# Early pass for the first two Strassen-Winograd products of the MLP up-projection, with partial sums kept in DRAM and a prefetched start of the down-projection

A Trainium2 kernel in Tile, reviewed for correctness before it was run.

## The reference

~~~python
import jax, jax.numpy as jnp
from jax import lax
import numpy as np
D_MODEL = 1024
BATCH = 1
SEQ = 2048
DEPTH = 1
D_MIX = 2 * D_MODEL
D_SSD = D_MIX // 2
SSD_HEAD_DIM = 64
SSD_HEADS = D_SSD // SSD_HEAD_DIM
SSD_GROUPS = 2
HEADS_PER_GROUP = SSD_HEADS // SSD_GROUPS
D_STATE = 128
SSD_CONV = 4
CHUNK = 128
D_XBC = D_SSD + 2 * SSD_GROUPS * D_STATE
D_CF = D_MIX - D_SSD
CF_KERNEL = 31
D_FF = 4 * D_MODEL
D_IN_PROJ = D_SSD + D_XBC + SSD_HEADS + 2 * D_CF
EPS = 1e-5
kernel_name = "hymba_style_ssd_conformer_hybrid"
def rmsnorm(x, w):
    xf = x.astype(jnp.float32)
    y = xf * lax.rsqrt(jnp.mean(xf * xf, axis=-1, keepdims=True) + EPS)
    return (y * w.astype(jnp.float32)).astype(x.dtype)
def layernorm(x, w, b):
    xf = x.astype(jnp.float32)
    mu = jnp.mean(xf, axis=-1, keepdims=True)
    var = jnp.mean(jnp.square(xf - mu), axis=-1, keepdims=True)
    y = (xf - mu) * lax.rsqrt(var + EPS)
    return (y * w.astype(jnp.float32) + b.astype(jnp.float32)).astype(x.dtype)
def gated_rmsnorm(y, z, w):
    g = (y * jax.nn.silu(z)).astype(jnp.float32)
    shp = g.shape
    g = g.reshape(shp[:-1] + (SSD_GROUPS, shp[-1] // SSD_GROUPS))
    g = g * lax.rsqrt(jnp.mean(g * g, axis=-1, keepdims=True) + EPS)
    return (g.reshape(shp) * w.astype(jnp.float32)).astype(y.dtype)
def causal_dwconv(u, w, b):
    k = w.shape[0]
    out = lax.conv_general_dilated(
        u, w[:, None, :].astype(u.dtype), window_strides=(1,), padding=[(k - 1, 0)],
        dimension_numbers=("NWC", "WIO", "NWC"), feature_group_count=u.shape[-1])
    return out + b.astype(u.dtype)
def ssd_chunked(xh, dt, a, bm, cm):
    b, s, _, p = xh.shape
    nc = s // CHUNK
    xr = (xh.astype(jnp.float32) * dt[..., None]).reshape(b, nc, CHUNK, SSD_GROUPS, HEADS_PER_GROUP, p)
    la = (dt * a).reshape(b, nc, CHUNK, SSD_GROUPS, HEADS_PER_GROUP)
    la = jnp.moveaxis(la, 2, -1)
    a_cs = jnp.cumsum(la, axis=-1)
    br = bm.astype(jnp.float32).reshape(b, nc, CHUNK, SSD_GROUPS, D_STATE)
    cr = cm.astype(jnp.float32).reshape(b, nc, CHUNK, SSD_GROUPS, D_STATE)
    causal = jnp.tril(jnp.ones((CHUNK, CHUNK), dtype=bool))
    seg = a_cs[..., :, None] - a_cs[..., None, :]
    decay = jnp.exp(jnp.where(causal, seg, -jnp.inf))
    cb = jnp.einsum("bclgn,bcsgn->bcgls", cr, br)
    y_diag = jnp.einsum("bcgls,bcghls,bcsghp->bclghp", cb, decay, xr)
    decay_st = jnp.exp(a_cs[..., -1:] - a_cs)
    states = jnp.einsum("bclgn,bcghl,bclghp->bcghpn", br, decay_st, xr)
    chunk_decay = jnp.exp(a_cs[..., -1])
    def step(hstate, inp):
        st, dc = inp
        return hstate * dc[..., None, None] + st, hstate
    h0 = jnp.zeros((b, SSD_GROUPS, HEADS_PER_GROUP, p, D_STATE), jnp.float32)
    _, prev = lax.scan(step, h0, (jnp.moveaxis(states, 1, 0), jnp.moveaxis(chunk_decay, 1, 0)))
    prev = jnp.moveaxis(prev, 0, 1)
    y_off = jnp.einsum("bclgn,bcghpn,bcghl->bclghp", cr, prev, jnp.exp(a_cs))
    return (y_diag + y_off).reshape(b, s, SSD_HEADS, p)
def hybrid_mixer(h, w_in, conv_ssd_w, conv_ssd_b, dt_bias, a_log, d_skip, ssd_norm_w,
                 conv_cf_w, conv_cf_b, cf_ln_w, cf_ln_b, w_out):
    b, s, _ = h.shape
    proj = h @ w_in.astype(h.dtype)
    i1 = D_SSD
    i2 = i1 + D_XBC
    i3 = i2 + SSD_HEADS
    i4 = i3 + D_CF
    z, xbc, dt_raw, glu_a, glu_b = jnp.split(proj, [i1, i2, i3, i4], axis=-1)
    xbc = jax.nn.silu(causal_dwconv(xbc, conv_ssd_w, conv_ssd_b))
    xs, bm, cm = jnp.split(xbc, [D_SSD, D_SSD + SSD_GROUPS * D_STATE], axis=-1)
    dt = jax.nn.softplus(dt_raw.astype(jnp.float32) + dt_bias.astype(jnp.float32))
    a = -jnp.exp(a_log.astype(jnp.float32))
    xh = xs.reshape(b, s, SSD_HEADS, SSD_HEAD_DIM)
    bm = bm.reshape(b, s, SSD_GROUPS, D_STATE)
    cm = cm.reshape(b, s, SSD_GROUPS, D_STATE)
    y = ssd_chunked(xh, dt, a, bm, cm) + d_skip.astype(jnp.float32)[:, None] * xh.astype(jnp.float32)
    y = gated_rmsnorm(y.reshape(b, s, D_SSD).astype(h.dtype), z, ssd_norm_w)
    u = glu_a * jax.nn.sigmoid(glu_b)
    u = causal_dwconv(u, conv_cf_w, conv_cf_b)
    u = jax.nn.silu(layernorm(u, cf_ln_w, cf_ln_b))
    return jnp.concatenate([y, u], axis=-1) @ w_out.astype(h.dtype)
def setup_inputs(seed: int = 0) -> dict:
    key = jax.random.key(seed)
    ks = jax.random.split(key, 24)
    nrm = lambda k, shp, sc: jax.random.normal(k, shp, jnp.float32) * sc
    L = DEPTH
    x = jax.random.normal(ks[0], (BATCH, SEQ, D_MODEL), jnp.float32)
    c = jax.random.normal(ks[1], (BATCH, D_MODEL), jnp.float32)
    w_ada = nrm(ks[2], (L, D_MODEL, 6 * D_MODEL), D_MODEL ** -0.5)
    b_ada = nrm(ks[3], (L, 6 * D_MODEL), 0.02)
    norm_mix_w = 1.0 + nrm(ks[4], (L, D_MODEL), 0.02)
    w_in = nrm(ks[5], (L, D_MODEL, D_IN_PROJ), D_MODEL ** -0.5)
    conv_ssd_w = nrm(ks[6], (L, SSD_CONV, D_XBC), SSD_CONV ** -0.5)
    conv_ssd_b = nrm(ks[7], (L, D_XBC), 0.02)
    dt0 = jnp.exp(jax.random.uniform(ks[8], (L, SSD_HEADS), jnp.float32,
                                     np.log(1e-3).astype(np.float32), np.log(1e-1).astype(np.float32)))
    dt_bias = dt0 + jnp.log(-jnp.expm1(-dt0))
    a_log = jnp.log(jax.random.uniform(ks[9], (L, SSD_HEADS), jnp.float32, 1.0, 16.0))
    d_skip = 1.0 + nrm(ks[10], (L, SSD_HEADS), 0.1)
    ssd_norm_w = 1.0 + nrm(ks[11], (L, D_SSD), 0.02)
    conv_cf_w = nrm(ks[12], (L, CF_KERNEL, D_CF), CF_KERNEL ** -0.5)
    conv_cf_b = nrm(ks[13], (L, D_CF), 0.02)
    cf_ln_w = 1.0 + nrm(ks[14], (L, D_CF), 0.02)
    cf_ln_b = nrm(ks[15], (L, D_CF), 0.02)
    w_out = nrm(ks[16], (L, D_MIX, D_MODEL), D_MIX ** -0.5)
    norm_mlp_w = 1.0 + nrm(ks[17], (L, D_MODEL), 0.02)
    w_mlp1 = nrm(ks[18], (L, D_MODEL, D_FF), D_MODEL ** -0.5)
    w_mlp2 = nrm(ks[19], (L, D_FF, D_MODEL), D_FF ** -0.5)
    norm_final_w = 1.0 + nrm(ks[20], (D_MODEL,), 0.02)
    return {"x": x, "c": c, "w_ada": w_ada, "b_ada": b_ada, "norm_mix_w": norm_mix_w,
            "w_in": w_in, "conv_ssd_w": conv_ssd_w, "conv_ssd_b": conv_ssd_b,
            "dt_bias": dt_bias, "a_log": a_log, "d_skip": d_skip, "ssd_norm_w": ssd_norm_w,
            "conv_cf_w": conv_cf_w, "conv_cf_b": conv_cf_b, "cf_ln_w": cf_ln_w, "cf_ln_b": cf_ln_b,
            "w_out": w_out, "norm_mlp_w": norm_mlp_w, "w_mlp1": w_mlp1, "w_mlp2": w_mlp2,
            "norm_final_w": norm_final_w}
def reference(x, c, w_ada, b_ada, norm_mix_w, w_in, conv_ssd_w, conv_ssd_b, dt_bias, a_log,
              d_skip, ssd_norm_w, conv_cf_w, conv_cf_b, cf_ln_w, cf_ln_b, w_out,
              norm_mlp_w, w_mlp1, w_mlp2, norm_final_w):
    c_act = jax.nn.silu(c)
    for l in range(DEPTH):
        mod = (c_act @ w_ada[l].astype(c.dtype) + b_ada[l].astype(c.dtype))[:, None, :]
        sh_mix, sc_mix, g_mix, sh_mlp, sc_mlp, g_mlp = jnp.split(mod, 6, axis=-1)
        h = rmsnorm(x, norm_mix_w[l]) * (1.0 + sc_mix) + sh_mix
        x = x + g_mix * hybrid_mixer(h, w_in[l], conv_ssd_w[l], conv_ssd_b[l], dt_bias[l], a_log[l],
                                     d_skip[l], ssd_norm_w[l], conv_cf_w[l], conv_cf_b[l],
                                     cf_ln_w[l], cf_ln_b[l], w_out[l])
        h = rmsnorm(x, norm_mlp_w[l]) * (1.0 + sc_mlp) + sh_mlp
        x = x + g_mlp * (jnp.square(jax.nn.relu(h @ w_mlp1[l].astype(h.dtype))) @ w_mlp2[l].astype(h.dtype))
    return rmsnorm(x, norm_final_w)
_first_inputs = setup_inputs
def setup_inputs(seed=0):
    import zlib
    import numpy as np
    out = dict(_first_inputs(seed))
    spreads = {}
    factors = {'norm_mix_w': 5.158,
     'conv_ssd_b': 7.232,
     'd_skip': 3.806,
     'ssd_norm_w': 7.338,
     'conv_cf_b': 8.0,
     'cf_ln_w': 8.0,
     'cf_ln_b': 8.0,
     'norm_mlp_w': 3.947,
     'norm_final_w': 2.896}
    for name, (base, spread) in spreads.items():
        noise = np.random.default_rng([zlib.crc32(name.encode()), seed]).standard_normal(out[name].shape)
        drawn = base * np.exp(spread * noise) if base else spread * noise
        out[name] = __import__('jax').numpy.asarray(drawn.astype(out[name].dtype))
    for name, factor in factors.items():
        out[name] = (out[name] * factor).astype(out[name].dtype)
    return out
_narrow_inputs = setup_inputs
def setup_inputs(seed=0):
    out = dict(_narrow_inputs(seed))
    wider = {'d_skip': 12.0,
     'ssd_norm_w': 3.61,
     'cf_ln_w': 4.82,
     'cf_ln_b': 4.62,
     'norm_mlp_w': 3.16,
     'norm_final_w': 3.36}
    for name, times in wider.items():
        mean = out[name].mean()
        out[name] = (mean + times * (out[name] - mean)).astype(out[name].dtype)
    return out
_drawn_inputs = setup_inputs
def setup_inputs(seed=0):
    import zlib
    import numpy as np
    out = dict(_drawn_inputs(seed))
    spreads = {}
    factors = {'d_skip': 8.0}
    for name, (base, spread) in spreads.items():
        noise = np.random.default_rng([zlib.crc32(name.encode()), seed]).standard_normal(out[name].shape)
        drawn = base * np.exp(spread * noise) if base else spread * noise
        out[name] = __import__('jax').numpy.asarray(drawn.astype(out[name].dtype))
    for name, factor in factors.items():
        out[name] = (out[name] * factor).astype(out[name].dtype)
    return out
~~~

## The kernel before

This version passed the check below.

Parts that the change does not touch are left out, as marked.

~~~python
from contextlib import ExitStack, contextmanager
import concourse.bass as bass
import concourse.tile as tile
from concourse import mybir
from concourse.masks import make_identity, make_upper_triangular
from concourse._compat import with_exitstack
F32 = mybir.dt.float32
F32R = mybir.dt.float32r
AF = mybir.ActivationFunctionType
ALU = mybir.AluOpType
MULT, ADD, SUB, MAX, MIN = ALU.mult, ALU.add, ALU.subtract, ALU.max, ALU.min
P = 128
S = 2048
D = 1024
KT = D // P
HALF = 1024
Q = 512
CH = 128
H = 16
DS = 128
TAPS = 31
EPS = 1e-5
HP = 16
C_C = 0
C_BADA = 8
C_NMIX = C_BADA + 48
C_NMLP = C_NMIX + 8
C_SNW = C_NMLP + 8
C_LNW = C_SNW + 8
C_LNB = C_LNW + 8
C_CFB = C_LNB + 8
C_D = C_CFB + 8
C_SB = C_D + 8
C_SW = C_SB + 12
C_CFW = C_SW + 48
C_DTB = C_CFW + 8 * TAPS
C_AL = C_DTB + 16
C_NF = C_AL + 16
NV = C_NF + 8
@with_exitstack
def tile_layer(ctx, tc, x, w_ada, w_mod, vecs, w_in, w_dt, w_out, w1, w2, out):
    nc = tc.nc
    V, A, G, T = nc.vector, nc.scalar, nc.gpsimd, nc.tensor
    def pool(name, bufs, **kw):
        return ctx.enter_context(tc.tile_pool(name=name, bufs=bufs, **kw))
# ... lines 46 to 55 left out
    def t_turn(tag, n, shape, dt=F32):
        i = turns.get(tag, 0)
        turns[tag] = i + 1
        return cp.tile(shape, dt, tag=f"{tag}{i % n}", name=nm(f"{tag}{i % n}_"))
    class Deal:
        def __init__(self, *ids):
            self.ids, self.n = ids, 0
        def __call__(self, dt=F32):
            self.n += 1
            i = self.ids[(self.n - 1) % len(self.ids)]
            return cp.tile([P, D], dt, tag=f"big{i}", name=nm(f"big{i}_"))
    def r2(t):
        return t.rearrange("p (a b) -> p a b", a=2)
    def t_tp(shape=None):
        t = t_turn("tp", 8, [P, D])
        return t if shape is None else t.rearrange("p (a b) -> p a b", a=shape)
    def t_at(tag, dt=F32):
        return cp.tile([P, D], dt, tag=tag, name=nm(f"{tag}_"))
    def t_sp(n=Q):
        return t_turn("sp", 3, [P, Q])[:, :n]
    def t_cu(shape):
        v = t_turn("cu", 2, [P, 2 * (HP + Q)])
        a, b = shape[1:]
        return v[:, : a * b].rearrange("p (a b) -> p a b", a=a)
    def t_ca(n=Q):
        return t_turn("ca", 5, [P, HP + Q])[:, :n]
    def t_cc():
        i = turns.get("cc", 0)
        turns["cc"] = i + 1
        tag = ("up0", "up1", "state")[i % 3]
        return cp.tile([P, Q], F32, tag=tag, name=nm(f"{tag}_"))
    def t_st(tag):
        return t_turn(tag, 2, [P, 4])
    def t_mm():
        return mm.tile([P, Q], F32, tag="mm", name=nm("mm"))
    def t_sm():
        return sm.tile([P, Q], F32, tag="sm", name=nm("sm"))
    def t_bm():
        return bm.tile([P, Q], F32, tag="bm", name=nm("bm"))
    def t_cp(shape, name, dt=F32):
        return cp.tile(shape, dt, tag=name, name=name)
    def t_dr(shape, name):
        return dp.tile(shape, F32, tag=name, name=name)
    @contextmanager
    def later(off=1000000):
        a = tc.cur_priority
        tc.cur_priority = a + off
        yield
        tc.cur_priority = a + 1
    @contextmanager
    def urgent():
        a = tc.cur_priority
        tc.cur_priority = 0
        yield
        tc.cur_priority = a + 1
    def f(ap):
# ... lines 112 to 114 left out
    tri = t_cp([P, P], "tri")
    make_upper_triangular(nc, tri, val=1.0, diag=True)
    ones = t_cp([P, P], "ones")
    G.memset(ones, 1.0)
    eps = t_cp([P, 1], "eps")
    G.memset(eps, EPS)
    vec = t_cp([P, NV], "vec")
    nc.sync.dma_start(vec, vecs)
    def col(base, j=0):
        return vec[:, base + j : base + j + 1]
    cs = t_cp([P, KT], "cs")
    A.activation(cs, vec[:, C_C : C_C + KT], AF.Silu)
    def ada_vec(i, half, dst):
        c0 = i * D + half * Q
        tmp = []
        def sums():
            acc = t_cu([P, 2, Q])[:, 0, :]
            tmp.append(acc)
            for k in range(KT):
                wt = t_ca()
                nc.gpsimd.dma_start(wt, w_ada[k * P : (k + 1) * P, c0 : c0 + Q])
                if k == 0:
                    V.tensor_scalar(acc, wt, cs[:, :1], None, MULT)
                else:
                    V.scalar_tensor_tensor(acc, wt, cs[:, k : k + 1], acc, MULT, ADD)
        def total():
            ps = t_sm()
            for j in range(4):
                T.matmul(ps[:, j : j + 1], lhsT=tmp[0][:, j * P : (j + 1) * P], rhs=ones[:, :1], start=True, stop=True)
            h = slice(half * 4, half * 4 + 4)
            V.tensor_tensor(dst[:, h], ps[:, :4], vec[:, C_BADA + c0 // P : C_BADA + c0 // P + 4], ADD)
        return sums, total
    def scale_of(dst, base, j=0, n=KT):
        d = dst[:, j : j + n]
        V.scalar_tensor_tensor(d, d, 1.0, vec[:, base + j : base + j + n], ADD, MULT)
    def rsqrt(src, n, dst, tmp_a, tmp_b):
        A.activation(tmp_a, src, AF.Sqrt, bias=eps, scale=1.0 / n)
        V.tensor_scalar(tmp_b, src, 1.0 / n, EPS, MULT, ADD)
        V.reciprocal(dst, tmp_a)
# ... lines 154 to 156 left out
        V.tensor_tensor(dst, dst, tmp_a, MULT)
    def chan_rsqrt(sq, n, nt=4, ps_tile=None, pre=""):
        ps_tile = ps_tile or t_sm
        return bcast(rsqrt_rows(sq, n, nt, ps_tile, pre), nt, ps_tile)
# ... lines 161 to 167 left out
    def bcast(rs, nt=4, ps_tile=t_sm):
# ... lines 169 to 171 left out
        return ps
    def lead_rs(xs, sq):
        for k in range(KT):
            sq_add(sq, xs[k], k == 0)
        return rsqrt_rows(sq, D)
    def lead_h(src, k, dst):
        h = r2(dst)
        tmp = t_sp()
        A.activation(tmp, src, AF.Identity, scale=g_mix[:, k : k + 1], bias=s_mix[:, k : k + 1])
        A.activation(h[:, 0, :], tmp, AF.Copy)
        V.tensor_tensor(h[:, 1, :], tmp, f(h[:, 0, :]), SUB)
        return h
    def sq_add(sq, src, first):
        o = sq if first else t_sp()
        A.activation(o, src, AF.Square)
        if not first:
            V.tensor_tensor(sq, sq, o, ADD)
    def t_sq():
        return t_turn("sq", 1, [P, Q])
    pend = []
    def nop():
# ... lines 193 to 196 left out
    def norm_x(q, g, res):
        tmp = {}
        def load():
            res.extend(load_x(q))
            tmp["sq"] = t_sq()
            for k in range(KT):
# ... lines 203 to 205 left out
        def scale():
            rs = bcast(tmp["rs"])
            for k in range(KT):
                V.scalar_tensor_tensor(res[k], res[k], g[:, k : k + 1], rs, MULT, MULT)
        return [load, rows, scale]
    def norm_h(src, sh, dst):
        h = r2(dst)
        A.activation(h[:, 0, :], src, AF.Identity, bias=sh)
        V.scalar_tensor_tensor(h[:, 1, :], src, sh, f(h[:, 0, :]), ADD, SUB)
        return h
    def t_wr():
        return t_turn("wr", 3, [P, D])
    def split_w(src, dst=None):
        raw = t_wr()
        nc.sync.dma_start(raw, src)
        hi, lo = dst or (t_turn("wh", 2, [P, D], F32R), t_turn("wl", 2, [P, D], F32R))
        with urgent():
            A.activation(hi, raw, AF.Copy)
            V.tensor_tensor(lo, raw, f(hi), SUB)
        return hi, lo
    def block_mm(ps, whl, acts, ks=range(KT)):
        hi, lo = whl
        for k in ks:
            a = acts[k]
            c = slice(k * P, (k + 1) * P)
            T.matmul(ps, lhsT=hi[:, c], rhs=a[:, 0, :], start=(k == 0), stop=False)
            T.matmul(ps, lhsT=hi[:, c], rhs=a[:, 1, :], start=False, stop=False)
            T.matmul(ps, lhsT=lo[:, c], rhs=a[:, 0, :], start=False, stop=(k == KT - 1))
    u_d = [t_dr([P, 2, HP + S // 2], f"u_d{t}") for t in range(KT)]
    v_d = [t_dr([P, KT, 4, 2, P], f"v_d{h}") for h in range(2)]
    m_d = [t_dr([P, 2 * KT, Q], f"m_d{q}") for q in range(4)]
    x2_d = [[t_dr([P, D], f"x2_d{h}_{t}") for t in range(KT)] for h in range(2)]
    hid_d = [[t_dr([P, D], f"hid_d{h}_{t}") for t in range(32)] for h in range(2)]
    ac_d = [t_dr([P, P], f"ac_d{h}") for h in range(2)]
    def load_x(q):
        res = []
        for j in range(4):
            t = t_tp(2)
            nc.sync.dma_start(t, x[q, :, 2 * j : 2 * j + 2, :])
            res += [t[:, 0, :], t[:, 1, :]]
        return res
    g_mix = t_cp([P, KT], "g_mix")
    s_mix = t_cp([P, KT], "s_mix")
    x0 = load_x(0)
    sq1 = t_cu([P, 2, Q])[:, 0, :]
    dt_raw = t_turn("up", 2, [P, HP + Q])[:, :P].rearrange("p (k h) -> p k h", h=H)
    nc.sync.dma_start(dt_raw, w_dt)
    dt_w = t_cp([P, KT, 2 * H], "dt_w", F32R)
    A.activation(dt_w[:, :, :H], dt_raw, AF.Copy)
    V.tensor_tensor(dt_w[:, :, H:], dt_raw, f(dt_w[:, :, :H]), SUB)
    stk = t_cp([2 * H, H], "stk")
    V.tensor_tensor(stk, ident[: 2 * H, :H], ident[: 2 * H, H : 2 * H], ADD)
    def dt_mm(ps, acts, ks):
        for k in ks:
            a = acts[k]
            T.matmul(ps[: 2 * H], lhsT=dt_w[:, k, :], rhs=a[:, 0, :], start=(k == 0), stop=False)
            T.matmul(ps[: 2 * H], lhsT=dt_w[:, k, :], rhs=a[:, 1, :], start=False, stop=(k == KT - 1))
    a_neg = t_cp([P, H], "a_neg")
    A.activation(a_neg, vec[:, C_AL : C_AL + H], AF.Exp)
    V.tensor_scalar(a_neg, a_neg, -1.0, None, MULT)
    state = t_cp([P, 2, Q], "state")
    V.memset(state, 0.0)
    halo = t_cp([P, 12, 3], "halo")
    G.memset(halo, 0.0)
    zpad = t_cp([P, 2, HP], "zpad")
    G.memset(zpad, 0.0)
    for t in range(KT):
        nc.gpsimd.dma_start(u_d[t][:, :, :HP], zpad)
    hsum = t_cp([P, KT, 16], "hsum")
    cw3 = vec[:, C_CFW : C_CFW + KT * TAPS].rearrange("p (t k) -> p t k", k=TAPS)
    G.tensor_copy(hsum[:, :, 0:1], cw3[:, :, 0:1])
    cw4 = cw3[:, :, 1:TAPS].rearrange("p t (i two) -> p t i two", two=2)
    V.tensor_tensor(hsum[:, :, 1:16], cw4[:, :, :, 0], cw4[:, :, :, 1], ADD)
    def conv_cf(half, t):
        L = Q
        u = t_cu([P, 2, HP + L])
        nc.gpsimd.dma_start(u, u_d[t][:, :, half * L : half * L + HP + L])
        x0, x1 = u[:, 0, :], u[:, 1, :]
        def w(k):
            return col(C_CFW, t * TAPS + k)
        s = t_ca(HP + L)
        V.tensor_tensor(s, x0, x1, ADD)
        a = t_ca()
        A.activation(a, x0[:, HP : HP + L], AF.Copy, scale=w(30))
        b = t_ca(L + 1)
        A.activation(b, x1[:, HP - 1 : HP + L], AF.Copy, scale=w(29))
        c = t_ca()
        A.activation(c, s[:, HP : HP + L], AF.Identity, scale=hsum[:, t, 15:16], bias=col(C_CFB, t))
        for i in range(1, 16):
            V.scalar_tensor_tensor(a, x0[:, HP - i : HP - i + L], w(30 - 2 * i), a, MULT, ADD)
            if i < 15:
                V.scalar_tensor_tensor(b, x1[:, HP - 1 - i : HP - i + L], w(29 - 2 * i), b, MULT, ADD)
            V.scalar_tensor_tensor(c, s[:, HP - i : HP - i + L], hsum[:, t, 15 - i : 16 - i], c, MULT, ADD)
        V.tensor_tensor(c, c, b[:, 1 : L + 1], SUB)
        V.tensor_tensor(c, c, a, SUB)
        V.scalar_tensor_tensor(a, a, col(C_CFB, t), b[:, 0:L], ADD, ADD)
        nc.gpsimd.dma_start(v_d[half][:, t, :, 0, :], a.rearrange("p (i n) -> p i n", n=P))
        nc.gpsimd.dma_start(v_d[half][:, t, :, 1, :], c.rearrange("p (i n) -> p i n", n=P))
    def ln_cf(q, i):
        W = 256
        ts = slice(i * W, (i + 1) * W)
        vs = []
        for j in range(2):
            v = t_cu([P, 4, W])
            nc.gpsimd.dma_start(v, v_d[q // 2][:, 4 * j : 4 * j + 4, (q % 2) * 2 + i].rearrange("p k two n -> p k (two n)"))
            vs.append(v)
        yield
        sa = t_ca().rearrange("p (j w) -> p j w", w=W)
        V.tensor_tensor(sa, vs[0][:, 0:2, :], vs[0][:, 2:4, :], ADD)
        V.tensor_tensor(sa, sa, vs[1][:, 0:2, :], ADD)
        V.tensor_tensor(sa, sa, vs[1][:, 2:4, :], ADD)
        V.tensor_tensor(sa[:, 0, :], sa[:, 0, :], sa[:, 1, :], ADD)
        yield
        ps = t_bm()
        T.matmul(ps[:, :W], lhsT=ones, rhs=sa[:, 0, :], start=True, stop=True)
        mu = sa[:, 1, :]
        A.activation(mu, ps[:, :W], AF.Copy, scale=1.0 / D)
        for j in range(2):
            V.tensor_tensor(vs[j], vs[j], mu[:, None, :].to_broadcast([P, 4, W]), SUB)
        sq = t_ca().rearrange("p (j w) -> p j w", w=W)
        for j in range(4):
            o = sq if j == 0 else t_bm().rearrange("p (j w) -> p j w", w=W)
            A.activation(o, vs[j // 2][:, (j % 2) * 2 : (j % 2) * 2 + 2, :], AF.Square)
            if j:
                V.tensor_tensor(sq, sq, o, ADD)
        V.tensor_tensor(sq[:, 0, :], sq[:, 0, :], sq[:, 1, :], ADD)
        yield
        yield
        rs = chan_rsqrt(sq[:, 0, :], D, 2, t_bm, "l")
        for j in range(2):
            V.tensor_tensor(vs[j], vs[j], rs[:, :W].unsqueeze(1).to_broadcast([P, 4, W]), MULT)
            for k in range(4):
                A.activation(vs[j][:, k, :], vs[j][:, k, :], AF.Silu, scale=col(C_LNW, 4 * j + k), bias=col(C_LNB, 4 * j + k))
            nc.gpsimd.dma_start(m_d[q][:, KT + 4 * j : KT + 4 * j + 4, ts], vs[j])
    def ln_steps(half):
        for qq in range(2):
            for i in range(2):
                yield from ln_cf(half * 2 + qq, i)
    def rest_of_ada():
        st = [ada_vec(2 + i, half, dst) for i, dst in enumerate(mods) for half in range(2)]
        def step(n):
            if n:
                st[n - 1][1]()
            if n < 8:
                st[n][0]()
            else:
                scale_of(g_mlp, C_NMLP)
        return [lambda n=n: step(n) for n in range(9)]
    mods = [t_cp([P, KT], n) for n in ("gate1", "s_mlp", "g_mlp", "gate2")]
    gate1, s_mlp, g_mlp, gate2 = mods
    ln = [ln_steps(0), ln_steps(1)]
    ada = rest_of_ada()
    def ln_step(half):
        next(ln[half], None)
    def ids(*ranges):
        return Deal(*(i for a, n in ranges for i in range(a, a + n)))
    def plan_of(m0, m1, b, t2, t3, t4):
        slots = [i for r in (b, t2, t3, t4) for a, n in r for i in range(a, a + n)]
        return [ids(*m0), ids(*m1), ids(*b), ids(*t2), ids(*t3), ids(*t4), Deal(*slots[0:8:2], *slots[1:8:2], *slots[8:]),
                [f"big{i}" for i in slots[-2:]]]
    plan = [
        plan_of([(0, 16)], [(16, 8), (0, 8)], [(8, 8)], [(24, 4)], [(16, 8)], [(0, 8)]),
        plan_of([(16, 12), (0, 4)], [(4, 8), (16, 8)], [(24, 4), (0, 4)], [(12, 4)], [(4, 8)], [(16, 8)]),
    ]
    def mix_prep(q, n, deal):
        k = n if q % 2 else (n + KT) % (2 * KT)
        r = t_wr().rearrange("p (a b) -> p a b", a=2)
        nc.sync.dma_start(r, m_d[q][:, k : k + 2, :])
        res = []
        for i in range(2):
            m = r2(deal(F32R))
            src, hi, lo = r[:, i, :], m[:, 0, :], m[:, 1, :]
            if k >= KT:
                src = src.rearrange("p (j two n) -> p j n two", j=2, two=2)
                hi, lo = (o.rearrange("p (j n two) -> p j n two", j=2, two=2) for o in (hi, lo))
            A.activation(hi, src, AF.Copy)
            V.tensor_tensor(lo, src, f(hi), SUB)
            res.append(m)
        return res
    d_hq = [Deal(*range(8)), Deal(*range(8, 16))]
# ... lines 386 to 388 left out
    for half in range(2):
        pre = {}
        if half == 0:
            hq0, held = [], {}
            pre = {b: [t_mm()] for b in W0}
            pre["dt"] = [t_bm()]
            wts = []
            for sg in range(4):
                wts.append([d_wm().rearrange("p (a b) -> p a b", a=2) for _ in range(4)])
                for j in range(4):
                    nc.sync.dma_start(wts[sg][j], w_mod[sg, j])
                held[W0[sg]] = split_w(w_in[W0[sg]], (d_bx(F32R), d_bx(F32R)))
            x1 = load_x(1)
            accs, PE_STAGES = {}, (0,)
            def mod_sum(sg):
                if sg in PE_STAGES:
                    return
                acc = accs[sg] = t_ca()
                for k in range(KT):
                    wt = wts[sg][k // 2][:, k % 2, :]
                    if k == 0:
                        V.tensor_scalar(acc, wt, cs[:, :1], None, MULT)
                    else:
                        V.scalar_tensor_tensor(acc, wt, cs[:, k : k + 1], acc, MULT, ADD)
            def mod_row(sg, ps, js):
                for k in (k for j in js for k in (2 * j, 2 * j + 1)):
                    T.matmul(ps[:1], lhsT=cs[:, k : k + 1], rhs=wts[sg][k // 2][:, k % 2, :], start=(k == 0), stop=(k == KT - 1))
            for sg in range(4):
                if sg in PE_STAGES:
# ... lines 418 to 422 left out
                    row = t_ca()[:1]
                    A.activation(row, ps[:1], AF.Copy)
                if sg == 0:
                    rs0 = bcast(rs0)
                ps = t_sm()
                for j in range(4):
                    c = slice(j * P, (j + 1) * P)
                    if sg in PE_STAGES:
                        T.matmul(ps[:, j : j + 1], lhsT=row[:, c], rhs=ones[:1, :1], start=True, stop=True)
                    else:
                        T.matmul(ps[:, j : j + 1], lhsT=accs[sg][:, c], rhs=ones[:, :1], start=True, stop=True)
# ... lines 434 to 485 left out
        NH = 8 * H
# ... lines 487 to 556 left out
        def ssd_chunk(g, c, bc, xs):
# ... lines 558 to 562 left out
            E = t_tp(8)
# ... lines 564 to 606 left out
            for j in range(4):
                xv = xs[j][:, l0 : l0 + CH]
                V.scalar_tensor_tensor(xv, xv, col(C_D, g * 4 + j), ps4[:, j * P : (j + 1) * P], MULT, ADD)
        def gate_mul(j, qq, xs, acc, ps):
            v = xs[j][:, qq * Q : (qq + 1) * Q]
            z = t_sp()
            A.activation(z, ps, AF.Silu)
            V.tensor_tensor(v, v, z, MULT)
            sq_add(acc[qq], v, j == 0)
        def gate_norm(g, qq, xs, acc):
            tmp, md = {}, m_d[half * 2 + qq]
            def rows():
# ... lines 619 to 692 left out
        with later():
            for t in range(KT):
                conv_cf(half, t)
    def mix_q(q, acts, x2, side, whl=None):
        qs = slice((q % 2) * Q, (q % 2) * Q + Q)
        sq = t_turn("ga", 2, [P, Q])
# ... lines 699 to 702 left out
        for mg in (0, 4):
            pss = {}
            for pos in range(2):
                for m in range(mg, mg + 4):
# ... lines 707 to 710 left out
                    for k in range(KT):
                        a = acts[pos * KT + k]
                        c = slice(k * P, (k + 1) * P)
                        T.matmul(ps, lhsT=hi[:, c], rhs=a[:, 0, :], start=(pos + k == 0), stop=False)
                        T.matmul(ps, lhsT=hi[:, c], rhs=a[:, 1, :], start=False, stop=False)
                        T.matmul(ps, lhsT=lo[:, c], rhs=a[:, 0, :], start=False, stop=(pos == 1 and k == KT - 1))
                    if pos == 1:
                        xm = x2[m][:, qs]
# ... lines 719 to 721 left out
                    if n < 16:
                        whl = split_w(ws[n])
                    side(n - 1)
        return sq
    x2s = [[], []]
    def load_x2(half, qq):
        x2 = x2s[half]
        if not x2:
            x2 += [t_at(f"tp{m}") for m in range(KT)]
        for m in range(KT):
            nc.sync.dma_start(x2[m][:, qq * Q : (qq + 1) * Q], x[half * 2 + qq, :, m, :])
    KP = KT // 2
    def split(src, hi, lo):
        A.activation(hi, src, AF.Copy)
        V.tensor_tensor(lo, src, f(hi), SUB)
    def split_x(src, deal):
        t = r2(deal(F32R))
        split(src, t[:, 0, :], t[:, 1, :])
        return t
    def mix(half, m0):
        x2 = x2s[half]
        d_m1, d_b, d_t2, d_t3, d_t4 = plan[half][1:6]
        hx = {b: [None] * KP for b in ("b11", "b21", "b22", "t1", "t2", "t3", "t4")}
        tmp = {}
        qs = [slice(qq * Q, (qq + 1) * Q) for qq in range(2)]
        def rows(qq, sq):
            tmp["rs"] = rsqrt_rows(sq, D)
        def spread():
            tmp["b"] = t_sq()
            A.activation(tmp["b"], bcast(tmp["rs"]), AF.Copy)
        def normed(k, qq):
            t = x2[k][:, qs[qq]]
            V.scalar_tensor_tensor(t, t, g_mlp[:, k : k + 1], tmp["b"], MULT, MULT)
            A.activation(t, t, AF.Identity, bias=s_mlp[:, k : k + 1])
            return t
        def first(kp):
            for j, b in enumerate(("b11", "b21")):
                hx[b][kp] = split_x(normed(2 * kp + j, 0), d_b)
        m1 = []
        def side(n):
            tick()
            if half == 0:
                ln_step(0)
            if n in (6, 7, 8, 9, 12, 13, 14, 15):
                m1.extend(mix_prep(half * 2 + 1, len(m1), d_m1))
        def keep(q):
            for m in range(KT):
                nc.gpsimd.dma_start(x2_d[half][m][:, qs[q]], x2[m][:, qs[q]])
        sq = mix_q(half * 2, m0, x2, side)
        keep(0)
        pend.extend([nop, lambda sq=sq: rows(0, sq), nop, spread] + [lambda kp=kp: first(kp) for kp in range(KP)])
        sq = mix_q(half * 2 + 1, m1, x2, lambda n: tick())
        tick(len(pend))
        keep(1)
        prep = w1_prep(plan[half][7])
        ws = [next(prep), next(prep)]
        def second():
            rows(1, sq)
            yield
            spread()
            h = lambda k, qq: x2[k][:, qs[qq]]
            for kp in range(KP):
                j0, j1 = 2 * kp, 2 * kp + 1
                normed(j0, 1)
                normed(j1, 1)
                V.tensor_tensor(h(j0, 0), h(j0, 1), h(j0, 0), SUB)
                t2 = t_sp()
                V.tensor_tensor(t2, h(j1, 1), h(j0, 0), ADD)
                hx["t2"][kp] = split_x(t2, d_t2)
                V.tensor_tensor(h(j1, 0), h(j1, 0), t2, SUB)
            yield
            for kp in range(KP):
                j0, j1 = 2 * kp, 2 * kp + 1
                V.tensor_tensor(h(j0, 1), h(j0, 1), h(j1, 1), ADD)
                hx["t3"][kp] = split_x(h(j0, 1), d_t3)
            yield
            for b, j, qq, d in (("t1", 0, 0, d_t3), ("t4", 1, 0, d_t4), ("b22", 1, 1, d_t4)):
                for kp in range(KP):
                    hx[b][kp] = split_x(h(2 * kp + j, qq), d)
                yield
        return hx, ws, prep, second()
    SEQ = (("a11", "b11"), ("a12", "b21"), ("s2", "t2"), ("s3", "t3"), ("s1", "t1"), ("a22", "t4"), ("s4", "b22"))
    NU = 16
    WC0 = ("wh0", "wl0", "wh1", "wl1", "wh0", "wl0", "wh1")
    WC = ("tp2", "tp3", "tp4", "wl1", "wh0", "wl0", "wh1")
    def w1_prep(sums0):
        def load(i):
            t = t_wr()
            nc.sync.dma_start(t, w1[i])
            return r2(t)
        x, y = load(0), load(1)
        for mp in range(NU):
            src = dict(a11=x[:, 1, :], a22=x[:, 0, :], a12=y[:, 1, :])
            for n in range(7):
                if n == 2:
                    s, u = (r2(t_at(t)) for t in (("tp0", "tp1") if mp else sums0))
                    with urgent():
                        V.tensor_tensor(s, y[:, 0:1, :].to_broadcast([P, 2, Q]), x, SUB)
                        V.tensor_tensor(u[:, 0, :], x[:, 1, :], s[:, 0, :], SUB)
                        V.tensor_tensor(u[:, 1, :], y[:, 1, :], u[:, 0, :], SUB)
                    src.update(s1=s[:, 0, :], s3=s[:, 1, :], s2=u[:, 0, :], s4=u[:, 1, :])
                    if mp + 1 < NU:
                        x1 = load(2 * mp + 2)
                t = r2(t_at((WC if mp else WC0)[n], F32R))
                with urgent():
                    split(src[SEQ[n][0]], t[:, 0, :], t[:, 1, :])
                if n == 6 and mp + 1 < NU:
                    x, y = x1, load(2 * mp + 3)
                yield t
    def up(half, hx, ws, prep, second):
        late = []
        for mp in range(NU):
            b1, b2, b3 = t_mm(), None, None
            c, outs = {}, []
            def act(i, l, src):
                if not outs:
                    outs.extend(t_at(f"tp{5 + (2 * mp + i) % 3}") for i in range(2))
                o = outs[i][:, l * Q : (l + 1) * Q]
                A.activation(o, src, AF.Relu)
                A.activation(o, o, AF.Square)
            def add(i, l, ps, other):
                t = t_sp()
                V.tensor_tensor(t, ps, other, ADD)
                if mp or n == 5:
                    act(i, l, t)
                else:
                    late.append(lambda: act(i, l, t))
            def copy(ps):
                t = t_cc()
                A.activation(t, ps, AF.Copy)
                return t
            for n, (_, b) in enumerate(SEQ):
                if n == 1:
                    b3 = t_mm()
                if n == 3:
                    b2 = t_mm()
                ps = (b1, b3, b1, b2, b1, b2, b1)[n]
                t = ws.pop(0)
                new = n in (0, 1, 3)
                for kp in range(KP):
                    x = hx[b][kp]
                    k = slice(kp * P, (kp + 1) * P)
                    T.matmul(ps, lhsT=t[:, 0, k], rhs=x[:, 0, :], start=new and kp == 0, stop=False, skip_group_check=True)
                    T.matmul(ps, lhsT=t[:, 0, k], rhs=x[:, 1, :], start=False, stop=False, skip_group_check=True)
                    T.matmul(ps, lhsT=t[:, 1, k], rhs=x[:, 0, :], start=False, stop=kp == KP - 1, skip_group_check=True)
                if n == 0:
                    c["p1"] = copy(b1)
                elif n == 1:
                    if mp:
                        add(0, 0, b3, c["p1"])
                elif n == 2:
                    c["u"] = copy(b1)
                elif n == 3:
                    c["p7"] = copy(b2)
                elif n == 4:
                    add(1, 1, b1, c["p7"])
                elif n == 5:
                    if mp == 0:
                        next(second)
                        late.append(lambda: add(0, 0, b3, c["p1"]))
                        for a in late:
                            a()
                    add(1, 0, b2, c["u"])
                else:
                    act(0, 1, b1)
                if mp == 0 and n < 5:
                    next(second)
                for _ in range((1, 1, 1, 1, 1, 3, 2)[n] if mp == 0 else 1):
                    if (t := next(prep, None)) is not None:
                        ws.append(t)
            for i in range(2):
                nc.gpsimd.dma_start(hid_d[half][2 * mp + i], outs[i])
    FB = 8
    NFB = 32 // FB
    def down(half):
        nxt = []
        acc = [t_at(f"tp{m}") for m in range(KT)]
        if half == 0:
            x2s[1].extend(acc)
        for m in range(KT):
            nc.sync.dma_start(acc[m], x2_d[half][m])
        hid = {}
        ring = plan[half][6]
        def load(kt):
            r = t_wr()
            nc.gpsimd.dma_start(r, hid_d[half][kt])
            hi, lo = (ring(F32R) for _ in range(2))
            split(r, hi, lo)
            hid[kt] = hi, lo
        def mms(ps, whl, kb, qq, ks):
            for k in ks:
                hi, lo = (t[:, qq * Q : (qq + 1) * Q] for t in hid[kb * FB + k])
                c = slice(k * P, (k + 1) * P)
                T.matmul(ps, lhsT=whl[0][:, c], rhs=hi, start=(k == 0), stop=False)
                T.matmul(ps, lhsT=whl[0][:, c], rhs=lo, start=False, stop=False)
                T.matmul(ps, lhsT=whl[1][:, c], rhs=hi, start=False, stop=(k == FB - 1))
        def evac(ps, m, qq):
            a = acc[m][:, qq * Q : (qq + 1) * Q]
            V.scalar_tensor_tensor(a, ps, gate2[:, m : m + 1], a, MULT, ADD)
        def final(qq, sq):
            tmp = {}
            tsl = slice(qq * Q, (qq + 1) * Q)
            def rows():
                tmp["rs"] = rsqrt_rows(sq, D)
            def spread():
                tmp["b"] = bcast(tmp["rs"])
                four(0)
            def four(m0):
                for m in range(m0, m0 + 4):
                    a = acc[m][:, tsl]
                    V.scalar_tensor_tensor(a, a, col(C_NF, m), tmp["b"], MULT, MULT)
                    nc.sync.dma_start(out[m * P : (m + 1) * P, (half * 2 + qq) * Q : (half * 2 + qq + 1) * Q], a)
            return [nop, rows, nop, spread, lambda: four(4)]
        for kt in range(FB):
            load(kt)
        for kb in range(NFB):
            if kb < NFB - 1:
                for m in range(KT):
                    whl = split_w(w2[kb, m])
                    pss = [t_mm(), t_mm()]
                    for ks in (range(5), range(5, FB)):
                        for qq in range(2):
                            mms(pss[qq], whl, kb, qq, ks)
                    for qq in range(2):
                        evac(pss[qq], m, qq)
                    if m < 6:
                        load((kb + 1) * FB + m)
                    if m == KT - 1:
                        load((kb + 1) * FB + 6)
                        load((kb + 1) * FB + 7)
                    if half == 0:
                        ln_step(1)
                continue
            for qq in range(2):
                sq = t_turn("ga", 2, [P, Q])
                tsl = slice(qq * Q, (qq + 1) * Q)
                for m in range(KT):
                    whl = split_w(w2[kb, m])
                    ps = t_mm()
                    mms(ps, whl, kb, qq, range(FB))
                    evac(ps, m, qq)
                    sq_add(sq, acc[m][:, tsl], m == 0)
                    tick()
                    if half == 0 and m % 2:
                        nxt += mix_prep(2, len(nxt), plan[1][0])
                pend.extend(final(qq, sq))
                if half == 0:
                    pend.append(lambda qq=qq: load_x2(1, qq))
        return nxt
    def prep4():
        for _ in range(2):
            m0.extend(mix_prep(0, len(m0), plan[0][0]))
    tick(2)
    pend[0:0] = [prep4]
    pend[3:3] = [prep4]
    for qq in range(2):
        load_x2(0, qq)
    up(0, *mix(0, m0))
    m0 = down(0)
    up(1, *mix(1, m0))
    down(1)
    tick(len(pend))
TC = {'auto_bufs': True}
OS = (D, S)
_INS = ["x", "w_ada", "w_mod", "vecs", "w_in", "w_dt", "w_out", "w1", "w2"]
def _layout(i):
    import numpy as np
    a = {k: np.asarray(v) for k, v in i.items()}
    def cols(v):
        return v.reshape(-1, P).T
    def taps(w, n):
        return w.reshape(w.shape[0], n, P).transpose(2, 1, 0).reshape(P, -1)
    def rep(v):
        return np.broadcast_to(v.reshape(1, -1), (P, v.size))
    vecs = np.concatenate(
        [
            cols(a["c"][0]), cols(a["b_ada"][0]), cols(a["norm_mix_w"][0]), cols(a["norm_mlp_w"][0]),
            cols(a["ssd_norm_w"][0]), cols(a["cf_ln_w"][0]), cols(a["cf_ln_b"][0]), cols(a["conv_cf_b"][0]),
            cols(np.repeat(a["d_skip"][0], 64)), cols(a["conv_ssd_b"][0]), taps(a["conv_ssd_w"][0], 12),
# ... lines 1001 to 1007 left out
    wcat = np.concatenate([w[:, :2560], w[:, 2576:]], axis=1)
    b1 = a["w_mlp1"][0].reshape(4, 2, P, 16, 2, P).transpose(3, 4, 1, 2, 0, 5).reshape(16, 2, 2, P, Q)
    w1 = np.stack([b1[:, 1, 1], b1[:, 0, 0], b1[:, 1, 0], b1[:, 0, 1]], axis=1)
    w1 = w1.reshape(16, 2, 2, P, Q).transpose(0, 1, 3, 2, 4)
    return {
        "x": a["x"][0].reshape(4, Q, KT, P).transpose(0, 3, 2, 1),
# ... lines 1014 to 1018 left out
        "w_out": a["w_out"][0].reshape(2, KT, P, KT, P).transpose(3, 0, 2, 1, 4).reshape(KT, 2, P, D),
        "w1": w1.reshape(32, P, D),
        "w2": a["w_mlp2"][0].reshape(4, KT, P, KT, P).transpose(0, 3, 2, 1, 4).reshape(4, KT, P, D),
    }
def kernel(**inputs):
    import numpy as np
    import concourse.bacc as bacc
    from concourse.bass_utils import run_bass_kernel_spmd
    nc = bacc.Bacc("TRN2", target_bir_lowering=False, num_devices=1, dynamic_dma_scratch_size=4096)
    lay = _layout(inputs)
    arrays, args = {}, []
    for name in _INS:
        v = np.ascontiguousarray(lay[name])
        arrays[f"in_{name}_dram"] = v
        args.append(nc.dram_tensor(f"in_{name}_dram", v.shape, mybir.dt.from_np(v.dtype), kind="ExternalInput").ap())
    args.append(nc.dram_tensor("out_0_dram", OS, F32, kind="ExternalOutput").ap())
    with tile.TileContext(nc, **TC) as tc:
        tile_layer(tc, *args)
    r = run_bass_kernel_spmd(nc, [arrays], core_ids=[0])
    return np.ascontiguousarray(r.results[0]["out_0_dram"].T).reshape(1, S, D)
~~~

## The change

For the first eight row-pair blocks, products A11·B11 and A12·B21 run in an `early` phase while the vector and scalar engines still form the T operands in `second()`. P1 is saved to `p1_d` and added back later, and the finished C11 quadrant goes straight to `hid_d`. The last `up` block also preloads the first eight hidden tiles and the first `w2` tile, so that `down` starts without a bubble. A fourth rotating slot, `cc`, makes room for the reloaded P1.

~~~diff
--- before.py
+++ after.py
@@ -81,9 +81,9 @@
         return t_turn("ca", 5, [P, HP + Q])[:, :n]
     def t_cc():
         i = turns.get("cc", 0)
         turns["cc"] = i + 1
-        tag = ("up0", "up1", "state")[i % 3]
+        tag = ("up0", "up1", "state", "cc")[i % 4]
         return cp.tile([P, Q], F32, tag=tag, name=nm(f"{tag}_"))
     def t_st(tag):
         return t_turn(tag, 2, [P, 4])
     def t_mm():
@@ -235,8 +235,9 @@
     v_d = [t_dr([P, KT, 4, 2, P], f"v_d{h}") for h in range(2)]
     m_d = [t_dr([P, 2 * KT, Q], f"m_d{q}") for q in range(4)]
     x2_d = [[t_dr([P, D], f"x2_d{h}_{t}") for t in range(KT)] for h in range(2)]
     hid_d = [[t_dr([P, D], f"hid_d{h}_{t}") for t in range(32)] for h in range(2)]
+    p1_d = [[t_dr([P, Q], f"p1_d{h}_{e}") for e in range(8)] for h in range(2)]
     ac_d = [t_dr([P, P], f"ac_d{h}") for h in range(2)]
     def load_x(q):
         res = []
         for j in range(4):
@@ -361,9 +362,9 @@
         return Deal(*(i for a, n in ranges for i in range(a, a + n)))
     def plan_of(m0, m1, b, t2, t3, t4):
         slots = [i for r in (b, t2, t3, t4) for a, n in r for i in range(a, a + n)]
         return [ids(*m0), ids(*m1), ids(*b), ids(*t2), ids(*t3), ids(*t4), Deal(*slots[0:8:2], *slots[1:8:2], *slots[8:]),
-                [f"big{i}" for i in slots[-2:]]]
+                [f"big{i}" for i in slots[-2:]], [f"big{i}" for i in slots[-4:-2]]]
     plan = [
         plan_of([(0, 16)], [(16, 8), (0, 8)], [(8, 8)], [(24, 4)], [(16, 8)], [(0, 8)]),
         plan_of([(16, 12), (0, 4)], [(4, 8), (16, 8)], [(24, 4), (0, 4)], [(12, 4)], [(4, 8)], [(16, 8)]),
     ]
@@ -772,14 +773,14 @@
         pend.extend([nop, lambda sq=sq: rows(0, sq), nop, spread] + [lambda kp=kp: first(kp) for kp in range(KP)])
         sq = mix_q(half * 2 + 1, m1, x2, lambda n: tick())
         tick(len(pend))
         keep(1)
-        prep = w1_prep(plan[half][7])
-        ws = [next(prep), next(prep)]
         def second():
+            yield
             rows(1, sq)
             yield
             spread()
+            yield
             h = lambda k, qq: x2[k][:, qs[qq]]
             for kp in range(KP):
                 j0, j1 = 2 * kp, 2 * kp + 1
                 normed(j0, 1)
@@ -788,51 +789,100 @@
                 t2 = t_sp()
                 V.tensor_tensor(t2, h(j1, 1), h(j0, 0), ADD)
                 hx["t2"][kp] = split_x(t2, d_t2)
                 V.tensor_tensor(h(j1, 0), h(j1, 0), t2, SUB)
-            yield
-            for kp in range(KP):
-                j0, j1 = 2 * kp, 2 * kp + 1
                 V.tensor_tensor(h(j0, 1), h(j0, 1), h(j1, 1), ADD)
-                hx["t3"][kp] = split_x(h(j0, 1), d_t3)
-            yield
-            for b, j, qq, d in (("t1", 0, 0, d_t3), ("t4", 1, 0, d_t4), ("b22", 1, 1, d_t4)):
+                yield
+            for b, j, qq, d in (("t3", 0, 1, d_t3), ("t1", 0, 0, d_t3), ("t4", 1, 0, d_t4), ("b22", 1, 1, d_t4)):
                 for kp in range(KP):
                     hx[b][kp] = split_x(h(2 * kp + j, qq), d)
-                yield
-        return hx, ws, prep, second()
+                    if kp % 2:
+                        yield
+        return hx, second()
     SEQ = (("a11", "b11"), ("a12", "b21"), ("s2", "t2"), ("s3", "t3"), ("s1", "t1"), ("a22", "t4"), ("s4", "b22"))
     NU = 16
-    WC0 = ("wh0", "wl0", "wh1", "wl1", "wh0", "wl0", "wh1")
+    NE = 8
+    WC0 = (None, None, "wh0", "wl0", "wh1", "wl1", "wh0")
     WC = ("tp2", "tp3", "tp4", "wl1", "wh0", "wl0", "wh1")
+    def t_raw(src, tag=None):
+        t = t_at(tag) if tag else t_wr()
+        nc.sync.dma_start(t, src)
+        return t
     def w1_prep(sums0):
-        def load(i):
-            t = t_wr()
-            nc.sync.dma_start(t, w1[i])
-            return r2(t)
-        x, y = load(0), load(1)
+        x, y = r2(t_raw(w1[0])), r2(t_raw(w1[1]))
         for mp in range(NU):
             src = dict(a11=x[:, 1, :], a22=x[:, 0, :], a12=y[:, 1, :])
-            for n in range(7):
+            for n in range(2 if mp < NE else 0, 7):
                 if n == 2:
                     s, u = (r2(t_at(t)) for t in (("tp0", "tp1") if mp else sums0))
-                    with urgent():
-                        V.tensor_tensor(s, y[:, 0:1, :].to_broadcast([P, 2, Q]), x, SUB)
-                        V.tensor_tensor(u[:, 0, :], x[:, 1, :], s[:, 0, :], SUB)
-                        V.tensor_tensor(u[:, 1, :], y[:, 1, :], u[:, 0, :], SUB)
+                    V.tensor_tensor(s, y[:, 0:1, :].to_broadcast([P, 2, Q]), x, SUB)
+                    V.tensor_tensor(u[:, 0, :], x[:, 1, :], s[:, 0, :], SUB)
+                    V.tensor_tensor(u[:, 1, :], y[:, 1, :], u[:, 0, :], SUB)
                     src.update(s1=s[:, 0, :], s3=s[:, 1, :], s2=u[:, 0, :], s4=u[:, 1, :])
                     if mp + 1 < NU:
-                        x1 = load(2 * mp + 2)
+                        x1 = r2(t_raw(w1[2 * mp + 2]))
                 t = r2(t_at((WC if mp else WC0)[n], F32R))
                 with urgent():
                     split(src[SEQ[n][0]], t[:, 0, :], t[:, 1, :])
                 if n == 6 and mp + 1 < NU:
-                    x, y = x1, load(2 * mp + 3)
+                    x, y = x1, r2(t_raw(w1[2 * mp + 3]))
                 yield t
-    def up(half, hx, ws, prep, second):
+    def product(ps, t, xs, new):
+        for kp in range(KP):
+            k = slice(kp * P, (kp + 1) * P)
+            hi, lo = t
+            T.matmul(ps, lhsT=hi[:, k], rhs=xs[kp][:, 0, :], start=new and kp == 0, stop=False, skip_group_check=True)
+            T.matmul(ps, lhsT=hi[:, k], rhs=xs[kp][:, 1, :], start=False, stop=False, skip_group_check=True)
+            T.matmul(ps, lhsT=lo[:, k], rhs=xs[kp][:, 0, :], start=False, stop=kp == KP - 1, skip_group_check=True)
+    def early(half, hx, second):
+        slots = [("wh0", "wl0"), ("wh1", "wl1"), plan[half][8]]
+        ws, pss = {}, {}
+        def weights(e):
+            raw = t_wr()
+            nc.sync.dma_start(r2(raw), w1[2 * e : 2 * e + 2, :, Q:].rearrange("t p c -> p t c"))
+            hi, lo = (t_at(t, F32R) for t in slots[e % 3])
+            with urgent():
+                split(raw, hi, lo)
+            ws[e] = r2(hi), r2(lo)
+        def one(e):
+            pss[e] = t_mm()
+            product(pss[e], [w[:, 0, :] for w in ws[e]], hx["b11"], True)
+            t = t_cc()
+            A.activation(t, pss[e], AF.Copy)
+            nc.gpsimd.dma_start(p1_d[half][e], t)
+            next(second)
+        def two(e):
+            product(pss[e], [w[:, 1, :] for w in ws[e]], hx["b21"], False)
+            t = t_turn("ga", 2, [P, Q])
+            A.activation(t, pss[e], AF.Relu)
+            A.activation(t, t, AF.Square)
+            nc.gpsimd.dma_start(hid_d[half][2 * e][:, :Q], t)
+            if e + 3 < NE:
+                weights(e + 3)
+            if e < NE - 4:
+                next(second)
+        weights(0)
+        weights(1)
+        one(0)
+        weights(2)
+        for e in range(1, NE):
+            one(e)
+            two(e - 1)
+        two(NE - 1)
+    def up(half, hx, second, ahead):
+        early(half, hx, second)
+        prep = w1_prep(plan[half][7])
+        ws = [next(prep), next(prep)]
         late = []
+        c1s = {}
+        def p1_load(mp):
+            if mp < NE:
+                c1s[mp] = t_cc()
+                nc.sync.dma_start(c1s[mp], p1_d[half][mp])
+        p1_load(0)
         for mp in range(NU):
-            b1, b2, b3 = t_mm(), None, None
+            kept = c1s.get(mp)
+            b1, b2, b3 = None, None, None
             c, outs = {}, []
             def act(i, l, src):
                 if not outs:
                     outs.extend(t_at(f"tp{5 + (2 * mp + i) % 3}") for i in range(2))
@@ -841,74 +891,99 @@
                 A.activation(o, o, AF.Square)
             def add(i, l, ps, other):
                 t = t_sp()
                 V.tensor_tensor(t, ps, other, ADD)
-                if mp or n == 5:
+                if mp or n > 4:
                     act(i, l, t)
                 else:
                     late.append(lambda: act(i, l, t))
             def copy(ps):
                 t = t_cc()
-                A.activation(t, ps, AF.Copy)
+                if kept is None:
+                    A.activation(t, ps, AF.Copy)
+                else:
+                    V.tensor_tensor(t, ps, kept, ADD)
                 return t
             for n, (_, b) in enumerate(SEQ):
+                if n < 2 and mp < NE:
+                    continue
+                if b1 is None:
+                    b1 = t_mm()
                 if n == 1:
                     b3 = t_mm()
                 if n == 3:
                     b2 = t_mm()
                 ps = (b1, b3, b1, b2, b1, b2, b1)[n]
                 t = ws.pop(0)
-                new = n in (0, 1, 3)
-                for kp in range(KP):
-                    x = hx[b][kp]
-                    k = slice(kp * P, (kp + 1) * P)
-                    T.matmul(ps, lhsT=t[:, 0, k], rhs=x[:, 0, :], start=new and kp == 0, stop=False, skip_group_check=True)
-                    T.matmul(ps, lhsT=t[:, 0, k], rhs=x[:, 1, :], start=False, stop=False, skip_group_check=True)
-                    T.matmul(ps, lhsT=t[:, 1, k], rhs=x[:, 0, :], start=False, stop=kp == KP - 1, skip_group_check=True)
+                product(ps, (t[:, 0, :], t[:, 1, :]), hx[b], n in ((2, 3) if mp < NE else (0, 1, 3)))
                 if n == 0:
                     c["p1"] = copy(b1)
                 elif n == 1:
-                    if mp:
-                        add(0, 0, b3, c["p1"])
+                    add(0, 0, b3, c["p1"])
                 elif n == 2:
                     c["u"] = copy(b1)
                 elif n == 3:
                     c["p7"] = copy(b2)
                 elif n == 4:
                     add(1, 1, b1, c["p7"])
+                    p1_load(mp + 1)
                 elif n == 5:
                     if mp == 0:
-                        next(second)
-                        late.append(lambda: add(0, 0, b3, c["p1"]))
+                        for _ in second:
+                            pass
                         for a in late:
                             a()
                     add(1, 0, b2, c["u"])
+                elif kept is None:
+                    act(0, 1, b1)
                 else:
-                    act(0, 1, b1)
+                    add(0, 1, b1, kept)
                 if mp == 0 and n < 5:
                     next(second)
-                for _ in range((1, 1, 1, 1, 1, 3, 2)[n] if mp == 0 else 1):
+                for _ in range(LEAD[n] if mp == 0 else 1):
                     if (t := next(prep, None)) is not None:
                         ws.append(t)
-            for i in range(2):
-                nc.gpsimd.dma_start(hid_d[half][2 * mp + i], outs[i])
+                if mp == NU - 1 and n:
+                    next(ahead, None)
+            nc.gpsimd.dma_start(hid_d[half][2 * mp][:, Q:] if mp < NE else hid_d[half][2 * mp], outs[0][:, Q:] if mp < NE else outs[0])
+            nc.gpsimd.dma_start(hid_d[half][2 * mp + 1], outs[1])
+    LEAD = (0, 0, 1, 1, 1, 3, 2)
     FB = 8
     NFB = 32 // FB
-    def down(half):
-        nxt = []
-        acc = [t_at(f"tp{m}") for m in range(KT)]
-        if half == 0:
-            x2s[1].extend(acc)
-        for m in range(KT):
-            nc.sync.dma_start(acc[m], x2_d[half][m])
-        hid = {}
+    def down_of(half):
+        hid, acc = {}, []
         ring = plan[half][6]
-        def load(kt):
-            r = t_wr()
-            nc.gpsimd.dma_start(r, hid_d[half][kt])
+        def load(kt, r):
             hi, lo = (ring(F32R) for _ in range(2))
             split(r, hi, lo)
             hid[kt] = hi, lo
+        def ahead():
+            w = t_raw(w2[0, 0])
+            raw = [t_raw(hid_d[half][k], t) for k, t in enumerate((None, "tp0", "tp1", None))]
+            first = [t_at(t, F32R) for t in ("tp2", "tp3")]
+            split(w, *first)
+            load(0, raw[0])
+            load(1, raw[1])
+            raw += [t_raw(hid_d[half][k]) for k in (4, 5)]
+            yield
+            load(2, raw[2])
+            load(3, raw[3])
+            raw += [t_raw(hid_d[half][k], t) for k, t in ((6, "tp0"), (7, "tp1"))]
+            yield
+            load(4, raw[4])
+            load(5, raw[5])
+            yield
+            load(6, raw[6])
+            load(7, raw[7])
+            hid["w"] = first
+            yield
+        def down():
+            return down_(half, hid, acc, lambda kt: load(kt, t_raw(hid_d[half][kt])))
+        return ahead(), down
+    def down_(half, hid, acc, load):
+        nxt = []
+        if half == 0:
+            x2s[1] = acc
         def mms(ps, whl, kb, qq, ks):
             for k in ks:
                 hi, lo = (t[:, qq * Q : (qq + 1) * Q] for t in hid[kb * FB + k])
                 c = slice(k * P, (k + 1) * P)
@@ -931,14 +1006,15 @@
                     a = acc[m][:, tsl]
                     V.scalar_tensor_tensor(a, a, col(C_NF, m), tmp["b"], MULT, MULT)
                     nc.sync.dma_start(out[m * P : (m + 1) * P, (half * 2 + qq) * Q : (half * 2 + qq + 1) * Q], a)
             return [nop, rows, nop, spread, lambda: four(4)]
-        for kt in range(FB):
-            load(kt)
         for kb in range(NFB):
             if kb < NFB - 1:
                 for m in range(KT):
-                    whl = split_w(w2[kb, m])
+                    if kb == 0:
+                        acc.append(t_at(f"tp{(4, 7, 5, 6, 0, 1, 2, 3)[m]}"))
+                        nc.sync.dma_start(acc[m], x2_d[half][m])
+                    whl = split_w(w2[kb, m]) if kb + m else hid["w"]
                     pss = [t_mm(), t_mm()]
                     for ks in (range(5), range(5, FB)):
                         for qq in range(2):
                             mms(pss[qq], whl, kb, qq, ks)
@@ -948,9 +1024,9 @@
                         load((kb + 1) * FB + m)
                     if m == KT - 1:
                         load((kb + 1) * FB + 6)
                         load((kb + 1) * FB + 7)
-                    if half == 0:
+                    if half == 0 and kb * KT + m > 3:
                         ln_step(1)
                 continue
             for qq in range(2):
                 sq = t_turn("ga", 2, [P, Q])
@@ -975,12 +1051,13 @@
     pend[0:0] = [prep4]
     pend[3:3] = [prep4]
     for qq in range(2):
         load_x2(0, qq)
-    up(0, *mix(0, m0))
-    m0 = down(0)
-    up(1, *mix(1, m0))
-    down(1)
+    for half in range(2):
+        hs = mix(half, m0)
+        ahead, down = down_of(half)
+        up(half, *hs, ahead)
+        m0 = down()
     tick(len(pend))
 TC = {'auto_bufs': True}
 OS = (D, S)
 _INS = ["x", "w_ada", "w_mod", "vecs", "w_in", "w_dt", "w_out", "w1", "w2"]
~~~

## The check

The check is the build for the chip, then a run in the instruction-level simulator with its race detector on. The run must end, and the outputs must be finite and agree with the reference within bounds. The ways it can end:

A. it passes
B. a data race: two accesses to the same memory (SBUF, PSUM or DRAM) that nothing orders, a PSUM bank conflict among them
C. a semaphore race: a wait that different increments can meet, or an increment or clear that is not ordered with a wait and can change what the wait sees
D. deadlock or hang: instructions wait on each other for ever, whether the build finds the cycle, the simulator stops, or the run times out
E. NaN or inf turns up in an output or on the way
F. wrong values: finite, but they differ from the reference by more than the check allows
G. a read of memory that was never written or still holds another tile's data, or an access out of bounds
H. the build refuses the kernel: no space, an operand or instruction that the hardware rules do not allow, or a check of the builder such as low-precision accumulation
I. the chip stops the program with an error

## The review, before the run

**Algebra.** For `mp < NE`, b1 starts at n=2 and b2 at n=3, which matches `n in ((2, 3) if mp < NE ...)`.
- `copy` gives u = P6+P1 and p7 = P7+P1.
- C22 = (P6+P5)+(P7+P1), and C21 = (P7+P4)+(P6+P1).
- C12 = (P6+P5+P3)+kept.
- C11 = P1+P2 comes from `two(e)`.

Each quadrant contains P1 exactly once.

**Weight layout.** `w1[2e]` is [A22|A11] and `w1[2e+1]` is [A21|A12]. The slice `[:, Q:]` therefore yields A11 and A12 in the order `one` and `two` use. Safe.

**PSUM.** `one` opens the bank with start=True, ScalarE reads it, and `two` adds with start=False. Each tile is one bank, so no other group clears its bits (the Trainium skill, "PSUM — Partial Sum Buffer"). The new adds have one PSUM input and one SBUF input. Safe.

**Generator count.** `second()` yields 1+1+1+4+8 = 15 times. `one` calls it 8 times, `two` 4 times, and n=2,3,4 of mp 0 add 3, giving 15. After `early`, t2, t3, t1 and half of t4 exist. t4 completes after n=2 and b22 after n=4, each before its product. No StopIteration.

**`ga`.** `rows(1, sq)` runs on call 2, inside `one(1)`, before `two(0)` takes a `ga` tile. Safe.

**`t_cc`, four slots.** Each block takes u, p7 and the next P1. kept(mp) sits in slot s, and the next tile there is u(mp+1), after n=6. Safe.

**`hid_d`.** Columns :Q come from `early` and Q: from `up` when mp<8; later blocks write both halves. Both writes precede the read in `ahead`. Safe.

**`ahead`.** It starts at mp 15, n=1, after the last weight split has been emitted.
- Loads 0–1 take the b11 slots, 2–3 b21, 4–5 t2 and 6–7 t3, each after that operand's last product.
- `wr`, tp0 and tp1 are reused only after their splits; tp2 and tp3 after n=0 and n=1.
- The `acc` tags are (4,7,5,6,0,1,2,3), and `hid["w"]` is used at m=0 before tp2/tp3 go to m=6,7.

**`ln_step(1)`.** 20 calls remain of 24, and 17 finish the generator before `m_d[2]` is read. Safe.

**Rebound `half`.** The new outer loop rebinds the name that earlier closures could see. `gate_norm` binds `md` when called, so the visible code is safe.

**Slot order, doubtful.** Two tags are reused out of code order.
- In half 0, `sums0` is big6/big7. Call 15 writes b22 kp3 into big7, and only then does LEAD[4] emit split n=6, which reads s4 from the old big7.
- At n=5, LEAD=3 emits the mp 1, n=4 split into wh0, while mp 0's n=6 weights in wh0 are read one product later.

Neither closes a cycle. The n=6 split needs only wh0 after product n=2, so it can run before the parked b22 write. Product n=6 does not need the mp 1 weights. The scheduler may reorder ready work, so both should resolve as waits. Half 1 repeats this with big22/big23.

**Space, doubtful.** The visible tags are:
- 28 big + 8 tp + 3 wr + 4 wh/wl tiles of 4 KiB: 176,128 bytes;
- cu, ca, sp, sq, ga, up, state: 39,616 bytes;
- constants: about 5,600 bytes.

That is about 221,300 bytes. The Trainium skill's "SBUF — State Buffer" gives 224 KiB active per partition. Less the 4,096 scratch, that is 225,280, about 3,950 more than this sum, which leaves out the tags in omitted lines. `cc` adds 2,048 to the sum.

**Numerics.** Only the fp32 addition order changes, and the hi/lo splits are the same.

The least trusted place is the SBUF room for `cc`, followed by the out-of-order reuse of big7 and wh0. Neither shows a definite failure.

A 66%, B 2%, C 1%, D 10%, E 1%, F 4%, G 2%, H 13%, I 1%.

Forecast: A.

## The result

The version passed the check. It also gave the right result on a Trainium2 chip.

## Which parts matter

Each of these was run through the same check:

- the change without its part at lines 860 to 881 (from `new = n in (0, 1, 3)`) of the kernel before: was refused by the build ("StopIteration:  /   line 1119, in kernel: tile_layer(tc, *args) /   line 1064, in tile_layer: up(half, *hs, ahead)")

## Why

The result is a pass, in the simulator and on a chip. The orderings below are read from the code; only the generator count was tested by a run with a part left out.

**Generator count.** `second()` yields 15 times: three around `rows` and `spread`, four in the `t2` loop, and two for each of `t3`, `t1`, `t4`, `b22`. `one` calls it eight times and `two` four times (`if e < NE - 4`). The products n=2, 3 and 4 of mp 0 make the last three calls. At n=5 the new code drains it with `for _ in second`, which tolerates an exhausted generator. The run that kept the old block, whose n=5 branch has a bare `next(second)`, was refused with StopIteration inside `up`. By the code that is the sixteenth call, so the margin is exactly zero. The message does not print the inner frame.

**P1 in every quadrant.** For mp below 8, b1 holds no P1, so it must come from `kept`. `V.tensor_tensor(t, ps, kept, ADD)` puts it in `u` and `p7`, from which C21 and C22 receive it. `add(0, 1, b1, kept)` puts it in C12. C11 gets it in PSUM, because `two` passes `new` as False. Passing True there, or keeping `act(0, 1, b1)` for these blocks, would drop P1 from a quadrant (not run). The start flag also moved, to `n in ((2, 3) if mp < NE else (0, 1, 3))`. The old tuple would leave b1's first matmul without a start (the run stopped before this could show).

**Half-written tiles.** For mp below 8 only columns `Q:` of `outs[0]` are produced in `up`, and only those are sent to `hid_d`. Sending the whole tile would copy unwritten bytes and overwrite C11 (not run).

**Slots used out of code order.** In half 0, `sums0` names big6 and big7. After product n=4 of mp 0, the fifteenth call writes the last `b22` tile into big7. The split for n=6, which reads s4 from the old big7, comes later in the code.

So the holder's last reader stands after the waiter. That reader needs only s4, already computed, and wh0, free after product n=2. It can be scheduled first, and the `b22` write then waits for the release. The same holds one step later: the n=4 weights of mp 1 wait for wh0 until product n=6 of mp 0, which does not need them. If either reader had needed what the waiter produces, the slots would have formed a cycle.

**`x2` tags against `up`.** `outs`, the later sums and the later weights reuse tp slots that hold `x2`. Their first writes come after the drain at n=5, because `late` delays `act` for n=4 and the mp 1 weights are emitted after it.

**`ahead`.** It is called after products n=1 to n=6 of the last block, the first time just after the last weight split is emitted. Its ring slots were last read by products n=0 (b11), n=1 (b21), n=2 (t2) and n=3 (t3), each already issued. `acc` takes tp4, 7, 5, 6, 0, 1, 2, 3, so the first `w2` weights in tp2 and tp3 are used at m=0, before m=6 and m=7 need those slots.

**Not settled.** The build shows that the new `cc` tag fits, but not how much room remains. `auto_bufs` is not described in what is shown. No run tested the big7 reuse, the fourth `t_cc` slot or the removal of `urgent()` from the sums apart from the rest of the change.

## On a chip

A simulator pass is by itself no proof for a chip. The `p1_d` round trip is written from one queue and read from another: the Trainium skill's "DMA: Bandwidth & Descriptors" says that sharing a queue or engine does not order two dependent DMAs, and that the issuing engine must wait on the first one's completion semaphore. Here the chip run also gave the right result, but no count of chip runs is shown.

## The review in hindsight

The forecast was right. The step that a separate run bears out is the count "15 times", matched to eight, four and three calls. The run with the old block left in place supports it, since one further `next(second)` stops the build. The handling of the out-of-order reuse also held: the review did not stop at "out of code order" but asked what the n=6 split needs, found "only wh0 after product n=2", and so no cycle.

Space was left open with 13% on H. The estimate of about 3,950 bytes before counting omitted tags could not be closed from the visible lines, and the build closed it.

## What to carry to other kernels

When work is driven by a hand-stepped generator, count its yields against every `next`, and check whether the last consumer uses a bare `next` or a drain; one bare `next` too many raises StopIteration and stops the build. When a product moves to an earlier phase, follow it into every sum that used it, together with the start flag and the partly written output tiles. When a slot is reused before its old tile's last read in code order, list what that read needs and check that none of it waits for the new tile.
